# SSD chunk decay matrix: segment subtraction moved into the ScalarE Exp bias, with the clamp fused into the mask multiply

A Trainium2 kernel in Tile, reviewed for correctness before it was run.

## The reference

~~~python
import math
import jax, jax.numpy as jnp
from jax import lax
import numpy as np
D_MODEL = 1024
BATCH = 1
SEQ = 1024
DEPTH = 1
CHUNK = 64
N_MIXERS = 2
N_SSM_LAYERS = (DEPTH + N_MIXERS - 1) // N_MIXERS
N_ATTN_LAYERS = DEPTH // N_MIXERS
SSM_EXPAND = 2
SSM_D_INNER = SSM_EXPAND * D_MODEL
SSM_HEAD_DIM = 64
SSM_HEADS = SSM_D_INNER // SSM_HEAD_DIM
SSM_GROUPS = 8
SSM_HPG = SSM_HEADS // SSM_GROUPS
SSM_STATE = 128
SSM_CONV = 4
SSM_CONV_DIM = SSM_D_INNER + 2 * SSM_GROUPS * SSM_STATE
SSM_IN_DIM = SSM_D_INNER + SSM_CONV_DIM + SSM_HEADS
DIFF_HEAD_DIM = 64
DIFF_HEADS = D_MODEL // (2 * DIFF_HEAD_DIM)
DIFF_V_DIM = 2 * DIFF_HEAD_DIM
Q_BLOCK = 128
FF_DIM = 4 * D_MODEL
DEEPNORM_ALPHA = (2 * DEPTH) ** 0.25
DEEPNORM_BETA = (8 * DEPTH) ** -0.25
EPS = 1e-5
kernel_name = "hybrid_ssd_diffattn_deepnorm_adaln"
def layer_norm(x, g, b):
    xf = x.astype(jnp.float32)
    mu = jnp.mean(xf, axis=-1, keepdims=True)
    xc = xf - mu
    var = jnp.mean(xc * xc, axis=-1, keepdims=True)
    y = xc * lax.rsqrt(var + EPS) * g.astype(jnp.float32) + b.astype(jnp.float32)
    return y.astype(x.dtype)
def causal_depthwise_conv(x, w, b):
    k = w[:, None, :].astype(x.dtype)
    y = lax.conv_general_dilated(x, k, window_strides=(1,), padding=[(SSM_CONV - 1, 0)],
                                 dimension_numbers=("NWC", "WIO", "NWC"),
                                 feature_group_count=x.shape[-1])
    return y + b
def ssd_scan(xdt, a, bm, cm):
    bsz, s = xdt.shape[:2]
    nc = s // CHUNK
    X = xdt.reshape(bsz, nc, CHUNK, SSM_GROUPS, SSM_HPG, SSM_HEAD_DIM)
    A = a.reshape(bsz, nc, CHUNK, SSM_GROUPS, SSM_HPG)
    Bc = bm.reshape(bsz, nc, CHUNK, SSM_GROUPS, SSM_STATE)
    Cc = cm.reshape(bsz, nc, CHUNK, SSM_GROUPS, SSM_STATE)
    A_cs = jnp.cumsum(A, axis=2)
    causal = jnp.tril(jnp.ones((CHUNK, CHUNK), dtype=bool))[:, :, None, None]
    seg = A_cs[:, :, :, None] - A_cs[:, :, None, :]
    decay = jnp.exp(jnp.where(causal, seg, -jnp.inf))
    cb = jnp.einsum('bclgn,bcsgn->bclsg', Cc, Bc)
    y_diag = jnp.einsum('bclsgr,bcsgrp->bclgrp', cb[..., None] * decay, X)
    decay_states = jnp.exp(A_cs[:, :, -1:] - A_cs)
    states = jnp.einsum('bclgn,bclgrp->bcgrpn', Bc, X * decay_states[..., None])
    chunk_decay = jnp.exp(A_cs[:, :, -1])
    def step(h, inp):
        s_c, d_c = inp
        return d_c[..., None, None] * h + s_c, h
    h0 = jnp.zeros_like(states[:, 0])
    _, prev = lax.scan(step, h0, (jnp.moveaxis(states, 1, 0), jnp.moveaxis(chunk_decay, 1, 0)))
    prev = jnp.moveaxis(prev, 0, 1)
    y_off = jnp.einsum('bclgn,bcgrpn->bclgrp', Cc, prev) * jnp.exp(A_cs)[..., None]
    return (y_diag + y_off).reshape(bsz, s, SSM_GROUPS, SSM_HPG, SSM_HEAD_DIM)
def gated_rmsnorm(y, z, w):
    bsz, s, _ = y.shape
    g = (y.astype(jnp.float32) * jax.nn.silu(z.astype(jnp.float32)))
    g = g.reshape(bsz, s, SSM_GROUPS, SSM_D_INNER // SSM_GROUPS)
    g = g * lax.rsqrt(jnp.mean(g * g, axis=-1, keepdims=True) + EPS)
    return (g.reshape(bsz, s, SSM_D_INNER) * w.astype(jnp.float32)).astype(z.dtype)
def ssd_mixer(u, w_in, conv_w, conv_b, dt_bias, a_log, d_skip, norm_w, w_out):
    bsz, s, _ = u.shape
    zxbcdt = u @ w_in
    z = zxbcdt[..., :SSM_D_INNER]
    xbc = zxbcdt[..., SSM_D_INNER:SSM_D_INNER + SSM_CONV_DIM]
    dt = zxbcdt[..., SSM_D_INNER + SSM_CONV_DIM:]
    xbc = jax.nn.silu(causal_depthwise_conv(xbc, conv_w, conv_b))
    xs = xbc[..., :SSM_D_INNER].reshape(bsz, s, SSM_GROUPS, SSM_HPG, SSM_HEAD_DIM)
    bm = xbc[..., SSM_D_INNER:SSM_D_INNER + SSM_GROUPS * SSM_STATE].reshape(bsz, s, SSM_GROUPS, SSM_STATE)
    cm = xbc[..., SSM_D_INNER + SSM_GROUPS * SSM_STATE:].reshape(bsz, s, SSM_GROUPS, SSM_STATE)
    dt = jax.nn.softplus(dt.astype(jnp.float32) + dt_bias.astype(jnp.float32))
    dt = dt.reshape(bsz, s, SSM_GROUPS, SSM_HPG)
    a = -jnp.exp(a_log.astype(jnp.float32)).reshape(SSM_GROUPS, SSM_HPG)
    y = ssd_scan(xs * dt[..., None], dt * a, bm, cm)
    y = y + d_skip.reshape(SSM_GROUPS, SSM_HPG)[:, :, None] * xs
    y = gated_rmsnorm(y.reshape(bsz, s, SSM_D_INNER).astype(u.dtype), z, norm_w)
    return y @ w_out
def diff_attention(u, w_qkv, lq1, lk1, lq2, lk2, subln_w, w_out, lambda_init):
    bsz, s, _ = u.shape
    qkv = u @ w_qkv
    q = qkv[..., :D_MODEL].reshape(bsz, s, DIFF_HEADS, 2, DIFF_HEAD_DIM).transpose(0, 2, 3, 1, 4)
    k = qkv[..., D_MODEL:2 * D_MODEL].reshape(bsz, s, DIFF_HEADS, 2, DIFF_HEAD_DIM).transpose(0, 2, 3, 1, 4)
    v = qkv[..., 2 * D_MODEL:].reshape(bsz, s, DIFF_HEADS, DIFF_V_DIM).transpose(0, 2, 1, 3)
    lam = (jnp.exp(jnp.sum(lq1.astype(jnp.float32) * lk1.astype(jnp.float32)))
           - jnp.exp(jnp.sum(lq2.astype(jnp.float32) * lk2.astype(jnp.float32))) + lambda_init)
    scale = DIFF_HEAD_DIM ** -0.5
    nq = s // Q_BLOCK
    qb = q.reshape(bsz, DIFF_HEADS, 2, nq, Q_BLOCK, DIFF_HEAD_DIM).transpose(3, 0, 1, 2, 4, 5)
    key_chunk = jnp.arange(s) // CHUNK
    def block(args):
        q_blk, idx = args
        sc = jnp.einsum('bhiqd,bhikd->bhiqk', q_blk, k).astype(jnp.float32) * scale
        q_chunk = (idx * Q_BLOCK + jnp.arange(Q_BLOCK)) // CHUNK
        mask = key_chunk[None, :] <= q_chunk[:, None]
        p = jax.nn.softmax(jnp.where(mask, sc, -jnp.inf), axis=-1)
        attn = p[:, :, 0] - lam * p[:, :, 1]
        return jnp.einsum('bhqk,bhkv->bhqv', attn.astype(v.dtype), v)
    o = lax.map(block, (qb, jnp.arange(nq)))
    o = o.transpose(1, 2, 0, 3, 4).reshape(bsz, DIFF_HEADS, s, DIFF_V_DIM).astype(jnp.float32)
    o = o * lax.rsqrt(jnp.mean(o * o, axis=-1, keepdims=True) + EPS)
    o = o * subln_w.astype(jnp.float32) * (1.0 - lambda_init)
    o = o.transpose(0, 2, 1, 3).reshape(bsz, s, DIFF_HEADS * DIFF_V_DIM).astype(u.dtype)
    return o @ w_out
def sq_relu_mlp(u, w1, w2):
    h = jax.nn.relu(u @ w1)
    return (h * h) @ w2
def setup_inputs(seed: int = 0) -> dict:
    key = jax.random.key(seed)
    ks = jax.random.split(key, 32)
    f32 = jnp.float32
    def nrm(k, shape, s):
        return s * jax.random.normal(k, shape, f32)
    NS, NA = N_SSM_LAYERS, N_ATTN_LAYERS
    dt0 = jnp.exp(jax.random.uniform(ks[14], (NS, SSM_HEADS), f32, math.log(1e-3), math.log(1e-1)))
    dt_bias = dt0 + jnp.log(-jnp.expm1(-dt0))
    return {
        "x": nrm(ks[0], (BATCH, SEQ, D_MODEL), 1.0),
        "c": nrm(ks[1], (BATCH, D_MODEL), 1.0),
        "ada_w": nrm(ks[2], (DEPTH, D_MODEL, 6 * D_MODEL), 0.5 * D_MODEL ** -0.5),
        "ada_b": nrm(ks[3], (DEPTH, 6 * D_MODEL), 0.02),
        "ln1_g": 1.0 + nrm(ks[4], (DEPTH, D_MODEL), 0.02),
        "ln1_b": nrm(ks[5], (DEPTH, D_MODEL), 0.02),
        "ln2_g": 1.0 + nrm(ks[6], (DEPTH, D_MODEL), 0.02),
        "ln2_b": nrm(ks[7], (DEPTH, D_MODEL), 0.02),
        "mlp_w1": nrm(ks[8], (DEPTH, D_MODEL, FF_DIM), D_MODEL ** -0.5),
        "mlp_w2": nrm(ks[9], (DEPTH, FF_DIM, D_MODEL), DEEPNORM_BETA * FF_DIM ** -0.5),
        "ssm_w_in": nrm(ks[10], (NS, D_MODEL, SSM_IN_DIM), D_MODEL ** -0.5),
        "ssm_conv_w": nrm(ks[11], (NS, SSM_CONV, SSM_CONV_DIM), SSM_CONV ** -0.5),
        "ssm_conv_b": nrm(ks[12], (NS, SSM_CONV_DIM), 0.02),
        "ssm_dt_bias": dt_bias,
        "ssm_a_log": jnp.log(jax.random.uniform(ks[15], (NS, SSM_HEADS), f32, 1.0, 16.0)),
        "ssm_d": 1.0 + nrm(ks[16], (NS, SSM_HEADS), 0.02),
        "ssm_norm_w": 1.0 + nrm(ks[17], (NS, SSM_D_INNER), 0.02),
        "ssm_w_out": nrm(ks[18], (NS, SSM_D_INNER, D_MODEL), DEEPNORM_BETA * SSM_D_INNER ** -0.5),
        "attn_w_qkv": nrm(ks[19], (NA, D_MODEL, 3 * D_MODEL), D_MODEL ** -0.5),
        "attn_lq1": nrm(ks[20], (NA, DIFF_HEAD_DIM), 0.1),
        "attn_lk1": nrm(ks[21], (NA, DIFF_HEAD_DIM), 0.1),
        "attn_lq2": nrm(ks[22], (NA, DIFF_HEAD_DIM), 0.1),
        "attn_lk2": nrm(ks[23], (NA, DIFF_HEAD_DIM), 0.1),
        "attn_subln_w": 1.0 + nrm(ks[24], (NA, DIFF_V_DIM), 0.02),
        "attn_w_out": nrm(ks[25], (NA, D_MODEL, D_MODEL), DEEPNORM_BETA * D_MODEL ** -0.5),
    }
def reference(x, c, ada_w, ada_b, ln1_g, ln1_b, ln2_g, ln2_b, mlp_w1, mlp_w2,
              ssm_w_in, ssm_conv_w, ssm_conv_b, ssm_dt_bias, ssm_a_log, ssm_d,
              ssm_norm_w, ssm_w_out, attn_w_qkv, attn_lq1, attn_lk1, attn_lq2,
              attn_lk2, attn_subln_w, attn_w_out):
    cond = jax.nn.silu(c)
    for i in range(DEPTH):
        mods = (cond @ ada_w[i] + ada_b[i])[:, None, :]
        sh1, sc1, g1, sh2, sc2, g2 = jnp.split(mods, 6, axis=-1)
        h = x * (1 + sc1) + sh1
        j = i // N_MIXERS
        if i % N_MIXERS == 0:
            y = ssd_mixer(h, ssm_w_in[j], ssm_conv_w[j], ssm_conv_b[j], ssm_dt_bias[j],
                          ssm_a_log[j], ssm_d[j], ssm_norm_w[j], ssm_w_out[j])
        else:
            lambda_init = 0.8 - 0.6 * math.exp(-0.3 * i)
            y = diff_attention(h, attn_w_qkv[j], attn_lq1[j], attn_lk1[j], attn_lq2[j],
                               attn_lk2[j], attn_subln_w[j], attn_w_out[j], lambda_init)
        x = layer_norm(DEEPNORM_ALPHA * x + g1 * y, ln1_g[i], ln1_b[i])
        h = x * (1 + sc2) + sh2
        x = layer_norm(DEEPNORM_ALPHA * x + g2 * sq_relu_mlp(h, mlp_w1[i], mlp_w2[i]), ln2_g[i], ln2_b[i])
    return x
_first_inputs = setup_inputs
def setup_inputs(seed=0):
    import zlib
    import numpy as np
    out = dict(_first_inputs(seed))
    spreads = {}
    factors = {'ada_b': 2.981,
     'ln1_g': 7.842,
     'ln1_b': 7.336,
     'ln2_g': 7.484,
     'ln2_b': 7.851,
     'ssm_conv_b': 8.0,
     'ssm_d': 33.29,
     'ssm_norm_w': 27.517}
    for name, (base, spread) in spreads.items():
        noise = np.random.default_rng([zlib.crc32(name.encode()), seed]).standard_normal(out[name].shape)
        drawn = base * np.exp(spread * noise) if base else spread * noise
        out[name] = __import__('jax').numpy.asarray(drawn.astype(out[name].dtype))
    for name, factor in factors.items():
        out[name] = (out[name] * factor).astype(out[name].dtype)
    return out
_narrow_inputs = setup_inputs
def setup_inputs(seed=0):
    out = dict(_narrow_inputs(seed))
    wider = {'ln2_g': 3.01, 'ln2_b': 3.07, 'ssm_dt_bias': 4.31, 'ssm_a_log': 5.21, 'ssm_d': 3.34}
    for name, times in wider.items():
        mean = out[name].mean()
        out[name] = (mean + times * (out[name] - mean)).astype(out[name].dtype)
    return out
_drawn_inputs = setup_inputs
def setup_inputs(seed=0):
    import zlib
    import numpy as np
    out = dict(_drawn_inputs(seed))
    spreads = {}
    factors = {}
    for name, (base, spread) in spreads.items():
        noise = np.random.default_rng([zlib.crc32(name.encode()), seed]).standard_normal(out[name].shape)
        drawn = base * np.exp(spread * noise) if base else spread * noise
        out[name] = __import__('jax').numpy.asarray(drawn.astype(out[name].dtype))
    for name, factor in factors.items():
        out[name] = (out[name] * factor).astype(out[name].dtype)
    return out
~~~

## The kernel before

This version passed the check below.

~~~python
import math
from contextlib import ExitStack
import concourse.bass as bass
import concourse.tile as tile
from concourse import mybir
from concourse.masks import make_identity
from concourse._compat import with_exitstack
F32 = mybir.dt.float32
F32R = mybir.dt.float32r
AF = mybir.ActivationFunctionType
ALU = mybir.AluOpType
PSUM = bass.MemoryType.PSUM
DRAM = bass.MemoryType.DRAM
P = 128
D = 1024
S = 1024
KT = D // P
NG = 8
HPG = 4
NH = 32
HD = 64
DI = 2048
FF = 4096
NF = FF // P
C = 128
NC = S // C
ALPHA = 2.0 ** 0.25
EPS = 1e-5
@with_exitstack
def trunk(ctx: ExitStack, tc: tile.TileContext, a: dict, out: bass.AP):
    nc = tc.nc
    vec, act, pool, pe, sp = nc.vector, nc.scalar, nc.gpsimd, nc.tensor, nc.sync
    dram = ctx.enter_context(tc.tile_pool(name="dram", bufs=1, space=DRAM))
    y_dram = [dram.tile([P, S], F32, name=f"y_dram{k}", tag=f"y_dram{k}") for k in range(DI // P)]
    a_dram = dram.tile([NC * NH, C], F32, name="a_dram")
    con = ctx.enter_context(tc.tile_pool(name="con", bufs=1))
    def const(shape, name, dt=F32):
        return con.tile(shape, dt, name=name, tag=name)
    phA = ExitStack()
    ca = phA.enter_context(tc.tile_pool(name="ca", bufs=1, reuse_waits="tile"))
    def consta(shape, name, dt=F32):
        return ca.tile(shape, dt, name=name, tag=name)
    c_sb = consta([P, KT], "c_sb")
    act.dma_start(c_sb, a["c"])
    adab = consta([P, 6, KT], "adab")
    act.dma_start(adab, a["ada_b_cols"])
    ident = const([P, P], "ident")
    make_identity(nc, ident)
    ones = consta([P, P], "ones")
    vec.memset(ones, 1.0)
    ones_r = consta([P, P], "ones_r", F32R)
    vec.tensor_copy(ones_r, ones)
    triu = consta([P, P], "triu")
    pool.affine_select(triu, ones, pattern=[[1, P]], compare_op=ALU.is_ge, fill=0.0, base=0, channel_multiplier=-1)
    trils = consta([P, P], "trils")
    pool.affine_select(trils, ones, pattern=[[-1, P]], compare_op=ALU.is_ge, fill=0.0, base=-1, channel_multiplier=1)
    ii = consta([P, 2, NH], "ii")
    vec.memset(ii, 0.0)
    for i in range(4):
        rows = slice(i * NH, (i + 1) * NH)
        vec.tensor_copy(ii[rows, i // 2, :], ident[rows, rows])
    eps_c = const([P, 1], "eps_c")
    vec.memset(eps_c, EPS)
    csil = consta([P, KT], "csil")
    act.activation(csil, c_sb, AF.Silu)
    mod2 = const([P, 2, KT], "mod2")
    g1b = const([P, D], "g1b")
    g2b = const([P, D], "g2b")
    ln1c = const([P, 2, KT], "ln1c")
    h2s = const([P, KT], "h2s")
    h2b = const([P, KT], "h2b")
    psm = ctx.enter_context(tc.tile_pool(name="psm", bufs=2, space=PSUM))
    mod1 = consta([P, KT, 2], "mod1")
    convw = consta([P, 32, 4], "convw")
    convb = consta([P, 32], "convb")
    dcol = consta([P, DI // P], "dcol")
    nwcol = consta([P, DI // P], "nwcol")
    dtb = consta([P, NH], "dtb")
    nega = consta([P, NH], "nega")
    dt = consta([P, NC, NH], "dt")
    acs = consta([P, NC, NH], "acs")
    wend = consta([P, NC, NH], "wend")
    dcb = consta([P, NC, NH], "dcb")
    hp = phA.enter_context(tc.tile_pool(name="hp", bufs=1, reuse_waits="tile"))
    hh = hp.tile([P, KT, S], F32R, name="hh", tag="hh")
    hl = hp.tile([P, KT, S], F32R, name="hl", tag="hl")
    wp = phA.enter_context(tc.tile_pool(name="wp", bufs=2, reuse_waits="tile"))
    queue = {}
    def load_behind(dst, src, what="head"):
        with tc.issue_after(queue[what]):
            sp.dma_start(dst, src)
    def high(src, hi, eng):
        return (act.copy if eng is act else eng.tensor_copy)(hi, src)
    def low(src, hi, lo, eng):
        eng.tensor_tensor(lo, src, hi.bitcast(F32), op=ALU.subtract)
    def split(src, hi, lo, e_hi, e_lo):
        high(src, hi, e_hi)
        low(src, hi, lo, e_lo)
    def passes(xh, xl, wh, wl):
        return ((wh, xh), (wl, xh), (wh, xl))
    def load_w(t):
        raw = wp.tile([P, KT, P], F32, name="wraw", tag="wraw", bufs=4)
        load_behind(raw, a["w_in"][t])
        hi = wp.tile([P, KT, P], F32R, name="whi", tag="whi")
        lo = wp.tile([P, KT, P], F32R, name="wlo", tag="wlo")
        split(raw, hi, lo, act, pool)
        return hi, lo
    def proj(t):
        hi, lo = load_w(t)
        ps = psm.tile([P, 2, 512], F32, name="mm", tag="mm")
        for hf in range(2):
            ts = slice(hf * 512, hf * 512 + 512)
            for k in range(KT):
                for i, (w_, x_) in enumerate(((hi, hh), (lo, hh), (hi, hl))):
                    pe.matmul(ps[:, hf, :], lhsT=w_[:, k, :], rhs=x_[:, k, ts],
                              start=(k == 0 and i == 0), stop=(k == KT - 1 and i == 2))
        return ps
    def conv(ps, ct, dst, tmp=None):
        src = ps.rearrange("p a b -> p (a b)")
        if tmp is None:
            act.activation(dst, src, AF.Identity, scale=convw[:, ct, 3:4], bias=convb[:, ct:ct + 1])
        else:
            act.copy(tmp, src)
            src = tmp
            vec.tensor_scalar(dst, src, convw[:, ct, 3:4], convb[:, ct:ct + 1], op0=ALU.mult, op1=ALU.add)
        for j in range(1, 4):
            vec.scalar_tensor_tensor(dst[:, j:S], src[:, 0:S - j], convw[:, ct, 3 - j:4 - j], dst[:, j:S],
                                     op0=ALU.mult, op1=ALU.add)
        act.activation(dst, dst, AF.Silu)
    sbA = ExitStack()
    gp = sbA.enter_context(tc.tile_pool(name="gp", bufs=2, side="right", reuse_waits="tile"))
    hd = ExitStack()
    psh = hd.enter_context(tc.tile_pool(name="psh", bufs=1, space=PSUM))
    hdp = hd.enter_context(tc.tile_pool(name="hdp", bufs=2, reuse_waits="tile"))
    hring = gp.tile([P, 2, S], F32, name="hring", tag="zt", bufs=1)
    hps = [psm.tile([P, 2, 512], F32, name="mm", tag="mm") for _ in range(2)]
    hps.append(psh.tile([P, 2, 512], F32, name="mmh", tag="mmh"))
    pd = psh.tile([4 * NH, 512], F32, name="pd", tag="pd")
    def head_mod(j):
        ada = hdp.tile([P, KT, 2 * P], F32, name="ada", tag="ada", bufs=3)
        for q in range(4 if j == 0 else 1):
            n = 2 if j == 0 else KT
            sp.dma_start(ada[:, q * n:(q + 1) * n, :], a["ada_a"][j][:, q * n:(q + 1) * n, :])
        xt = hdp.tile([P, S], F32, name="xt", tag="xt", bufs=3)
        sp.dma_start(xt, a["xT"][j])
        wr = hdp.tile([P, 3 * P], F32, name="wr", tag="wr")
        queue["head"] = sp.dma_start(wr, a["w_head"][j]).ins
        if j == 2:
            sp.dma_start(convw, a["conv_w"])
            sp.dma_start(convb, a["conv_b"])
        if j == 0:
            wdr = gp.tile([P, KT, NH], F32, name="wdr", tag="Bt")
            sp.dma_start(wdr, a["w_dt"])
            wd = hdp.tile([P, KT, 6 * NH], F32R, name="wd", tag="wd", bufs=1)
            zeros = consta([P, 2 * NH], "zeros")
            vec.memset(zeros, 0.0)
            for q in (0, 4):
                vec.tensor_copy(wd[:, :, q * NH:(q + 2) * NH], zeros.unsqueeze(1).broadcast_to([P, KT, 2 * NH]))
            split(wdr, wd[:, :, 2 * NH:3 * NH], wd[:, :, 3 * NH:4 * NH], vec, vec)
            queue["wd"] = wd
        wh = hdp.tile([P, 3 * P], F32R, name="wh", tag="wh")
        wl = hdp.tile([P, 3 * P], F32R, name="wl", tag="wl")
        split(wr, wh, wl, act, pool)
        acc = hdp.tile([P, 2, 2 * P], F32, name="macc", tag="macc")
        for k in range(KT):
            av_ = acc[:, k % 2, :]
            if k < 2:
                vec.tensor_scalar(av_, ada[:, k, :], csil[:, k:k + 1], None, op0=ALU.mult)
            else:
                vec.scalar_tensor_tensor(av_, ada[:, k, :], csil[:, k:k + 1], av_, op0=ALU.mult, op1=ALU.add)
        pm = psh.tile([P, 2], F32, name="pm", tag="pm")
        parts = 2 if j < 4 else 1
        if parts == 1:
            vec.tensor_tensor(acc[:, 0, :], acc[:, 0, :], acc[:, 1, :], op=ALU.add)
        for i in range(2):
            for q in range(parts):
                mm_ = pe.matmul(pm[:, i:i + 1], lhsT=acc[:, q, i * P:(i + 1) * P], rhs=ones[:, 0:1],
                                start=(q == 0), stop=(q == parts - 1))
        queue["pm"] = mm_.ins
        vec.tensor_scalar(mod1[:, j, 0:1], pm[:, 0:1], adab[:, 1, j:j + 1], 1.0, op0=ALU.add, op1=ALU.add)
        vec.tensor_scalar(mod1[:, j, 1:2], pm[:, 1:2], adab[:, 0, j:j + 1], None, op0=ALU.add)
        hf32 = hring[:, j % 2, :]
        act.activation(hh[:, j, :], xt, AF.Identity, scale=mod1[:, j, 0:1], bias=mod1[:, j, 1:2])
        act.activation(hf32, xt, AF.Identity, scale=mod1[:, j, 0:1], bias=mod1[:, j, 1:2])
        low(hf32, hh[:, j, :], hl[:, j, :], vec if j % 2 == 0 or j == KT - 1 else pool)
        return wh, wl
    def head_mm(j, w, lo):
        wh, wl = w
        wd = queue["wd"]
        for n in range(3):
            for hf in range(2):
                ts = slice(hf * 512, hf * 512 + 512)
                for w_, x_ in (((wh, hl), ) if lo else ((wh, hh), (wl, hh))):
                    pe.matmul(hps[n][:, hf, :], lhsT=w_[:, n * P:(n + 1) * P], rhs=x_[:, j, ts],
                              start=(j == 0 and w_ is wh and not lo), stop=(j == KT - 1 and lo))
        for hf in range(2):
            pe.matmul(pd, lhsT=wd[:, j, (2 - 2 * hf) * NH:(6 - 2 * hf) * NH],
                      rhs=(hl if lo else hh)[:, j, hf * 512:hf * 512 + 512],
                      start=(j == 0 and not lo and hf == 0), stop=(j == KT - 1 and lo and hf == 1))
    w = head_mod(0)
    for j in range(KT):
        head_mm(j, w, False)
        nxt = head_mod(j + 1) if j + 1 < KT else None
        with tc.issue_after(queue["pm"]):
            head_mm(j, w, True)
        w = nxt
    load_behind(dcol[0:64, :], a["ssm_d"][0:1, :].partition_broadcast(64).squeeze(1))
    load_behind(dcol[64:128, :], a["ssm_d"][1:2, :].partition_broadcast(64).squeeze(1))
    load_behind(nwcol, a["norm_w"])
    sp.dma_start(dtb, a["dt_bias"].partition_broadcast(P).squeeze(1))
    sp.dma_start(nega, a["a_log"].partition_broadcast(P).squeeze(1))
    load_behind(ln1c, a["ln1_cols"])
    def new_group():
        return dict(
            B=gp.tile([P, S], F32, name="Bt", tag="Bt"),
            C=gp.tile([P, S], F32, name="Ct", tag="Ct"),
            x=gp.tile([P, 2, S], F32, name="xs", tag="xs"),
            y=[None, None],
        )
    groups = [new_group()]
    for ps, ct, dst in zip(hps, (16, 24, 0), (groups[0]["B"], groups[0]["C"], groups[0]["x"][:, 0, :])):
        conv(ps, ct, dst, hdp.tile([P, S], F32, name="ctmp", tag="ada", bufs=3))
    dtv = hdp.tile([4 * NH, 512], F32, name="dtv", tag="xt", bufs=3)
    act.copy(dtv, pd)
    pdt = psh.tile([P, NC, NH], F32, name="pdt", tag="pm")
    for c in range(NC):
        pe.matmul(pdt[:, c, :], lhsT=dtv[:, (c % 4) * C:(c % 4 + 1) * C], rhs=ii[:, c // 4, :], start=True, stop=True)
    scr = hdp.tile([P, 8, NC, NH], F32, name="scr", tag="ada", bufs=3)
    names = []
    def small(name):
        names.append(name)
        return scr[:, len(names) - 1]
    v = small("v")
    vec.tensor_tensor(v, pdt, dtb.unsqueeze(1).broadcast_to([P, NC, NH]), op=ALU.add)
    e = small("e")
    vec.scalar_tensor_tensor(e, v, -1.0, v, op0=ALU.mult, op1=ALU.max)
    act.activation(e, e, AF.Exp, scale=-1.0)
    den = small("den")
    vec.tensor_scalar(den, e, 2.0, None, op0=ALU.add)
    vec.reciprocal(den, den)
    vec.tensor_tensor(e, e, den, op=ALU.mult)
    s2 = small("s2")
    vec.tensor_tensor(s2, e, e, op=ALU.mult)
    pl = small("pl")
    vec.tensor_scalar(pl, s2, 1.0 / 15.0, None, op0=ALU.mult)
    for q in (13, 11, 9, 7, 5, 3):
        vec.scalar_tensor_tensor(pl, pl, 1.0 / q, s2, op0=ALU.add, op1=ALU.mult)
    vec.scalar_tensor_tensor(pl, pl, 1.0, e, op0=ALU.add, op1=ALU.mult)
    vec.tensor_scalar(v, v, 0.0, None, op0=ALU.max)
    vec.scalar_tensor_tensor(dt, pl, 2.0, v, op0=ALU.mult, op1=ALU.add)
    act.activation(nega, nega, AF.Exp)
    av = small("av")
    vec.scalar_tensor_tensor(av, dt, -1.0, nega.unsqueeze(1).broadcast_to([P, NC, NH]), op0=ALU.mult, op1=ALU.mult)
    avf = av.rearrange("p a b -> p (a b)")
    for lhs, dst, fn in ((triu, acs, AF.Copy), (trils, wend, AF.Exp), (ones, dcb, AF.Exp)):
        pa = psh.tile([P, NC * NH], F32, name="pa", tag="pm")
        pe.matmul(pa, lhsT=lhs, rhs=avf, start=True, stop=True)
        if fn == AF.Copy:
            vec.tensor_copy(dst.rearrange("p a b -> p (a b)"), pa)
        else:
            act.activation(dst.rearrange("p a b -> p (a b)"), pa, fn)
    acsf = acs.rearrange("p a b -> p (a b)")
    pat = psh.tile([P, 2, P], F32, name="pat", tag="pm")
    for i in range(2):
        pe.transpose(pat[:, i, :], acsf[:, i * P:(i + 1) * P], identity=ident)
    at = scr[:, 7].rearrange("p a b -> p (a b)").rearrange("p (i l) -> p i l", i=2)
    vec.tensor_copy(at, pat)
    sp.dma_start(a_dram.rearrange("(i p) l -> p i l", p=P), at)
    hd.close()
    ssp = sbA.enter_context(tc.tile_pool(name="ssp", bufs=2, reuse_waits="tile"))
    pss = sbA.enter_context(tc.tile_pool(name="pss", bufs=1, space=PSUM, reuse_waits="tile"))
    def ssd_chunk(g, c):
        G = groups[g]
        ts = slice(c * C, (c + 1) * C)
        hs = slice(g * HPG, (g + 1) * HPG)
        last = c == NC - 1
        if c % 4 == 0:
            G["y"][c // 4] = ssp.tile([P, 2, 512], F32, name="y", tag="y", bufs=3)
        yt = G["y"][c // 4]
        ar = ssp.tile([P, HPG, C], F32, name="ar", tag="ar")
        r0 = c * NH + g * HPG
        sp.dma_start(ar, a_dram[r0:r0 + HPG, :].partition_broadcast(P))
        px = pss.tile([P, 512], F32, name="px", tag="px")
        pe.transpose(px[:, 0:P], G["x"][:, 0, ts], identity=ident)
        pe.transpose(px[:, P:2 * P], G["x"][:, 1, ts], identity=ident)
        if not last:
            pe.transpose(px[:, 2 * P:3 * P], G["B"][:, ts], identity=ident)
        pe.matmul(px[:, 3 * P:4 * P], lhsT=G["B"][:, ts], rhs=G["C"][:, ts], start=True, stop=True)
        X = ssp.tile([P, HPG, HD], F32, name="X", tag="X")
        vec.tensor_tensor(X, px[:, 0:2 * P].rearrange("p (h d) -> p h d", h=HPG),
                          dt[:, c, hs].unsqueeze(2).broadcast_to([P, HPG, HD]), op=ALU.mult)
        cbm = ssp.tile([P, C], F32, name="cbm", tag="cbm")
        vec.tensor_tensor(cbm, px[:, 3 * P:4 * P], triu, op=ALU.mult)
        if not last:
            bt = ssp.tile([P, P], F32, name="bt", tag="bt")
            vec.tensor_copy(bt, px[:, 2 * P:3 * P])
            xd = ssp.tile([P, HPG, HD], F32, name="xd", tag="xd")
            vec.tensor_tensor(xd, X, wend[:, c, hs].unsqueeze(2).broadcast_to([P, HPG, HD]), op=ALU.mult)
        dec = ssp.tile([P, HPG, C], F32, name="dec", tag="dec")
        for h in range(HPG):
            vec.tensor_scalar(dec[:, h, :], ar[:, h, :], acs[:, c, g * HPG + h:g * HPG + h + 1], 0.0,
                              op0=ALU.subtract, op1=ALU.min)
        act.activation(dec, dec, AF.Exp)
        vec.tensor_tensor(dec, dec, cbm.unsqueeze(1).broadcast_to([P, HPG, C]), op=ALU.mult)
        if c > 0:
            ea = ssp.tile([P, HPG, C], F32, name="ea", tag="ea")
            act.activation(ea, ar, AF.Exp)
            pool.tensor_tensor(ea, ea, G["C"][:, ts].unsqueeze(1).broadcast_to([P, HPG, C]), op=ALU.mult)
        py = pss.tile([P, 2, C], F32, name="py", tag="py")
        H = G.get("H")
        for j in range(2):
            for i in range(2):
                h = 2 * j + i
                pe.matmul(py[i * HD:(i + 1) * HD, j, :], lhsT=X[:, h, :], rhs=dec[:, h, :],
                          start=True, stop=(c == 0))
            if c > 0:
                for i in range(2):
                    h = 2 * j + i
                    pe.matmul(py[i * HD:(i + 1) * HD, j, :], lhsT=H[:, h, :], rhs=ea[:, h, :],
                              start=False, stop=True)
        for j in range(2):
            o = (c % 4) * C
            vec.scalar_tensor_tensor(yt[:, j, o:o + C], G["x"][:, j, ts], dcol[:, 2 * g + j:2 * g + j + 1],
                                     py[:, j, :], op0=ALU.mult, op1=ALU.add)
        if not last:
            pst = pss.tile([P, HPG, HD], F32, name="pst", tag="pst")
            pe.matmul(pst.rearrange("p h d -> p (h d)"), lhsT=bt, rhs=xd.rearrange("p h d -> p (h d)"),
                      start=True, stop=True)
            hn = ssp.tile([P, HPG, HD], F32, name="hn", tag="hn")
            if c == 0:
                vec.tensor_copy(hn, pst)
            else:
                vec.tensor_tensor(hn, H, dcb[:, c, hs].unsqueeze(2).broadcast_to([P, HPG, HD]), op=ALU.mult)
                vec.tensor_tensor(hn, hn, pst, op=ALU.add)
            G["H"] = hn
    def gate(g, T):
        G = groups[g]
        yt = G["y"][T]
        ts = slice(T * 512, T * 512 + 512)
        gt = yt
        pool.tensor_tensor(gt, yt, G["z"][:, :, ts], op=ALU.mult)
        s0 = ssp.tile([P, 512], F32, name="s0", tag="s0")
        s1 = ssp.tile([P, 512], F32, name="s1", tag="s1")
        act.activation(s0, gt[:, 0, :], AF.Square)
        sq = act.activation(s1, gt[:, 1, :], AF.Square)
        with tc.issue_after(sq.ins):
            act.preload_act_table_set("natural_log_exp_and_others")
        vec.tensor_tensor(s0, s0, s1, op=ALU.add)
        sh = ssp.tile([P, 512], F32R, name="sh", tag="sh")
        sl = ssp.tile([P, 512], F32R, name="sl", tag="sl")
        split(s0, sh, sl, vec, vec)
        pr = pss.tile([P, 512], F32, name="pr", tag="pr")
        pe.matmul(pr, lhsT=ones_r, rhs=sh, start=True, stop=False)
        pe.matmul(pr, lhsT=ones_r, rhs=sl, start=False, stop=True)
        m = ssp.tile([P, 512], F32, name="m", tag="s1")
        vec.tensor_scalar(m, pr, 1.0 / 256.0, EPS, op0=ALU.mult, op1=ALU.add)
        r = ssp.tile([P, 512], F32, name="r", tag="sl")
        act.activation(r, m, AF.Ln)
        act.activation(r, r, AF.Exp, scale=-0.5)
        q = ssp.tile([P, 512], F32, name="q", tag="s0")
        act.activation(q, r, AF.Square)
        vec.tensor_tensor(q, m, q, op=ALU.mult)
        vec.scalar_tensor_tensor(r, q, 3.0, r, op0=ALU.subtract, op1=ALU.mult)
        for j in range(2):
            vec.scalar_tensor_tensor(gt[:, j, :], gt[:, j, :], nwcol[:, 2 * g + j:2 * g + j + 1], r,
                                     op0=ALU.mult, op1=ALU.mult)
            sp.dma_start(y_dram[2 * g + j][:, ts], gt[:, j, :])
    def mods_block(b):
        acc = ssp.tile([P, 512], F32, name="mac", tag="mac", bufs=1)
        for kq in range(4):
            ad = ssp.tile([P, 2, 512], F32, name="adr", tag="adr", bufs=1)
            sp.dma_start(ad, a["ada_r"][b, kq])
            for i in range(2):
                k = kq * 2 + i
                if k == 0:
                    vec.tensor_scalar(acc, ad[:, 0, :], csil[:, 0:1], None, op0=ALU.mult)
                else:
                    vec.scalar_tensor_tensor(acc, ad[:, i, :], csil[:, k:k + 1], acc, op0=ALU.mult, op1=ALU.add)
        pm = pss.tile([P, 512], F32, name="pmr", tag="pr")
        if b < 4:
            for i in range(4):
                pe.matmul(pm[:, i:i + 1], lhsT=acc[:, i * P:(i + 1) * P], rhs=ones[:, 0:1], start=True, stop=True)
            w, o = b // 2, (b % 2) * 4
            vec.tensor_tensor(mod2[:, w, o:o + 4], pm[:, 0:4], adab[:, 3 + w, o:o + 4], op=ALU.add)
        else:
            pe.matmul(pm, lhsT=ones, rhs=acc, start=True, stop=True)
            dst = (g1b if b < 6 else g2b)[:, (b % 2) * 512:(b % 2) * 512 + 512]
            vec.tensor_tensor(dst, pm, dst, op=ALU.add)
    load_behind(g1b, a["ada_b_rows"][0:1, :].partition_broadcast(P).squeeze(1))
    load_behind(g2b, a["ada_b_rows"][1:2, :].partition_broadcast(P).squeeze(1))
    vec.tensor_scalar(nwcol, nwcol, -0.5, None, op0=ALU.mult)
    def emit_z(g, j):
        if j == 0:
            groups[g]["z"] = gp.tile([P, 2, S], F32, name="zt", tag="zt", bufs=1)
        ps = proj(2 * g + j)
        act.activation(groups[g]["z"][:, j, :], ps.rearrange("p a b -> p (a b)"), AF.Silu)
    work = []
    def pop(n):
        for _ in range(min(n, len(work))):
            work.pop(0)()
    debt = 0.0
    slots = []
    for g in range(NG):
        slots += [("B", g, 0), ("C", g, 0), ("x", g, 0), ("x", g, 1)]
        if g > 0:
            slots += [("z", g - 1, 0), ("z", g - 1, 1)]
    slots += [("z", NG - 1, 0), ("z", NG - 1, 1)]
    slots = slots[3:]
    for n, (kind, g, j) in enumerate(slots):
        if kind == "B":
            groups.append(new_group())
        if kind == "z":
            emit_z(g, j)
            if j == 1:
                work += [lambda g=g: gate(g, 0), lambda g=g: gate(g, 1)]
        else:
            base = {"B": 32 + g, "C": 40 + g, "x": 16 + 2 * g + j}[kind]
            ps = proj(base)
            conv(ps, base - 16, groups[g]["x"][:, j, :] if kind == "x" else groups[g][kind])
            if kind == "x" and j == 1:
                work += [lambda g=g, c=c: ssd_chunk(g, c) for c in range(NC)]
        if n % 5 == 0 and n // 5 < 8:
            mods_block(n // 5)
        debt += 2.0 if g == NG - 1 else 10.0 / 6.0
        pop(int(debt))
        debt -= int(debt)
    pop(len(work))
    sbA_close = sbA.close
    sbA_close()
    phA.close()
    ps2 = ctx.enter_context(tc.tile_pool(name="ps2", bufs=2, space=PSUM, reuse_waits="tile"))
    per = ctx.enter_context(tc.tile_pool(name="per", bufs=1, side="right", reuse_waits="tile"))
    h2h = per.tile([P, KT, S], F32R, name="h2h", tag="h2h")
    h2l = per.tile([P, KT, S], F32R, name="h2l", tag="h2l")
    res = per.tile([P, NC, D], F32, name="res", tag="res")
    def rstd_of(pl_, var, n, nm):
        m = pl_.tile([P, n], F32, name="rm" + nm, tag="rm" + nm)
        vec.tensor_scalar(m, var, EPS, None, op0=ALU.add)
        r = pl_.tile([P, n], F32, name="rr" + nm, tag="rr" + nm)
        act.activation(r, m, AF.Ln)
        act.activation(r, r, AF.Exp, scale=-0.5)
        q = pl_.tile([P, n], F32, name="rq" + nm, tag="rq" + nm)
        vec.tensor_tensor(q, r, r, op=ALU.mult)
        vec.tensor_tensor(q, q, m, op=ALU.mult)
        vec.tensor_scalar(q, q, -0.5, 1.5, op0=ALU.mult, op1=ALU.add)
        vec.tensor_tensor(r, r, q, op=ALU.mult)
        return r
    lnp = ctx.enter_context(tc.tile_pool(name="lnp", bufs=1, reuse_waits="tile"))
    lg = lnp.tile([P, D], F32, name="lg", tag="lg")
    lbb = lnp.tile([P, D], F32, name="lbb", tag="lbb")
    ob = ExitStack()
    ob_pool = ob.enter_context(tc.tile_pool(name="ob", bufs=2, side="right", reuse_waits="tile"))
    yp0 = ExitStack()
    yp0_pool = yp0.enter_context(tc.tile_pool(name="yp0", bufs=1, reuse_waits="tile"))
    vec.scalar_tensor_tensor(h2s, mod2[:, 1, :], 1.0, ln1c[:, 0, :], op0=ALU.add, op1=ALU.mult)
    vec.scalar_tensor_tensor(h2b, mod2[:, 1, :], 1.0, ln1c[:, 1, :], op0=ALU.add, op1=ALU.mult)
    vec.tensor_tensor(h2b, h2b, mod2[:, 0, :], op=ALU.add)
    def ln1(T, sts):
        mv = lnp.tile([P, 4, 2], F32, name="mv", tag="mv")
        for t in range(4):
            vec.bn_aggr(mv[:, t, :], sts[t].rearrange("p a b -> p (a b)"))
        r = rstd_of(lnp, mv[:, :, 1], 4, "1")
        for t in range(4):
            row = res[:, T * 4 + t, :]
            vec.tensor_scalar(row, row, mv[:, t, 0:1], r[:, t:t + 1], op0=ALU.subtract, op1=ALU.mult)
        ts = slice(T * 512, T * 512 + 512)
        for k in range(KT):
            if k % 2 == 0:
                pt = ps2.tile([P, 2, 512], F32, name="mm2", tag="mm2")
            for t in range(4):
                pe.transpose(pt[:, k % 2, t * P:(t + 1) * P], res[:, T * 4 + t, k * P:(k + 1) * P], identity=ident)
            h2 = lnp.tile([P, 512], F32, name="h2", tag="h2", bufs=2)
            act.activation(h2, pt[:, k % 2, :], AF.Identity, scale=h2s[:, k:k + 1], bias=h2b[:, k:k + 1])
            queue["h2"] = high(h2, h2h[:, k, ts], vec).ins
            low(h2, h2h[:, k, ts], h2l[:, k, ts], vec if k % 2 == 0 else pool)
    def residual(T):
        for t in range(4):
            row = res[:, T * 4 + t, :]
            vec.tensor_tensor(row, row, lg, op=ALU.mult)
            vec.tensor_tensor(row, row, lbb, op=ALU.add)
    KL = 2
    def y_tiles(T, k, yp):
        if T == 1 and k < KT:
            return h2h[:, k, 512:1024], h2l[:, k, 512:1024]
        return [yp.tile([P, 512], F32R, name=f"y{i}_{k}", tag=f"y{i}_{k}") for i in range(2)]
    def out_pass(T, Dh, yt, yp, sts):
        ds_ = slice(Dh * 512, Dh * 512 + 512)
        po = [psm.tile([P, 2, 512], F32, name="mm", tag="mm") if Dh == 0 else
              ps2.tile([P, 2, 512], F32, name="mm2", tag="mm2") for _ in range(2)]
        ws = []
        for k in range(16):
            wr = ob_pool.tile([P, 512], F32, name="owr", tag="owr", bufs=3)
            queue["w"] = sp.dma_start(wr, a["w_out"][k][:, ds_]).ins
            if Dh == 0:
                yr = ob_pool.tile([P, 512], F32, name="yr", tag="yr")
                sp.dma_start(yr, y_dram[k][:, T * 512:T * 512 + 512])
            wh = ob_pool.tile([P, 512], F32R, name="owh", tag="owh", bufs=3)
            wl = ob_pool.tile([P, 512], F32R, name="owl", tag="owl", bufs=3)
            hi_eng = vec if T == 0 and Dh == 0 and k < 3 else act
            if T == 1 and Dh == 1:
                vec.tensor_tensor(wr, wr, g1b[:, ds_], op=ALU.mult)
            high(wr, wh, hi_eng)
            if Dh == 0:
                yt.append(y_tiles(T, k, yp))
                first = high(yr, yt[k][0], hi_eng)
            if hi_eng is vec:
                with tc.issue_after(first.ins):
                    low(wr, wh, wl, vec)
            else:
                low(wr, wh, wl, pool)
            if Dh == 0:
                low(yr, yt[k][0], yt[k][1], vec)
            ws.append((wh, wl))
            ks = [k] if k < 16 - KL else range(16 - KL, 16) if k == 15 else []
            for t in range(4):
                sl = slice(t * P, (t + 1) * P)
                for k_ in ks:
                    (wh_, wl_), (yh_, yl_) = ws[k_], yt[k_]
                    for i, (l_, r_) in enumerate(((yh_, wh_), (yh_, wl_), (yl_, wh_))):
                        pe.matmul(po[t // 2][:, t % 2, :], lhsT=l_[:, sl], rhs=r_,
                                  start=(k_ == 0 and i == 0), stop=(k_ == 15 and i == 2))
            if Dh == 0 and k % 4 == 0:
                t = T * 4 + k // 4
                load_behind(res[:, t, :], a["x"][t], "w")
        for t in range(4):
            tm = po[t // 2][:, t % 2, :]
            if not (T == 1 and Dh == 1):
                tm = ob_pool.tile([P, 512], F32, name="tm", tag="tm", bufs=2)
                vec.tensor_tensor(tm, po[t // 2][:, t % 2, :], g1b[:, ds_], op=ALU.mult)
            row = res[:, T * 4 + t, ds_]
            vec.scalar_tensor_tensor(row, row, ALPHA, tm, op0=ALU.mult, op1=ALU.add)
            if Dh == 0:
                sts.append(lnp.tile([P, 2, 6], F32, name="st1", tag="st1", bufs=8))
            vec.bn_stats(sts[t][:, Dh, :], row)
    yt, sts = [], []
    out_pass(0, 0, yt, yp0_pool, sts)
    out_pass(0, 1, yt, yp0_pool, sts)
    load_behind(lg, a["ln_rows"][0:1, :].partition_broadcast(P).squeeze(1), "w")
    load_behind(lbb, a["ln_rows"][1:2, :].partition_broadcast(P).squeeze(1), "w")
    vec.tensor_scalar(lg, lg, ALPHA, None, op0=ALU.mult)
    vec.tensor_scalar(lbb, lbb, ALPHA, None, op0=ALU.mult)
    yp0.close()
    mpa = ctx.enter_context(tc.tile_pool(name="mpa", bufs=2, reuse_waits="tile"))
    def load1(f):
        w1r = mpa.tile([P, KT, P], F32, name="w1r", tag="w1r")
        sp.dma_start(w1r, a["w1"][f])
        wh = mpa.tile([P, KT, P], F32R, name="w1h", tag="w1h")
        wl = mpa.tile([P, KT, P], F32R, name="w1l", tag="w1l")
        split(w1r, wh, wl, act, pool)
        return wh, wl
    ln1(0, sts)
    residual(0)
    with tc.tile_pool(name="yp1", bufs=1, reuse_waits="tile") as yp1:
        yt, sts = [], []
        out_pass(1, 0, yt, yp1, sts)
        w1s = [load1(0), load1(1)]
        out_pass(1, 1, yt, yp1, sts)
    ob.close()
    mp = ctx.enter_context(tc.tile_pool(name="mp", bufs=2, reuse_waits="tile"))
    u = {}
    w2 = {}
    def load2(f, eng=vec):
        w2r = mp.tile([P, D], F32, name="w2r", tag="w2r")
        sp.dma_start(w2r, a["w2"][f])
        eng.tensor_tensor(w2r, w2r, g2b, op=ALU.mult)
        if f < NF - 1:
            w2h = mp.tile([P, D], F32R, name="w2h", tag="w2h", bufs=3)
            w2l = mp.tile([P, D], F32R, name="w2l", tag="w2l", bufs=3)
        else:
            w2h = mpa.tile([P, D], F32R, name="w1h", tag="w1h")
            w2l = mpa.tile([P, D], F32R, name="w1l", tag="w1l")
        split(w2r, w2h, w2l, act, pool)
        w2[f] = (w2h, w2l)
    def up(f, w1, halves):
        wh, wl = w1
        n = len(halves)
        ps = psm.tile([P, 2, 512], F32, name="mm", tag="mm")
        for hf in halves:
            ts = slice(hf * 512, hf * 512 + 512)
            for k in range(KT):
                for i, (w_, x_) in enumerate(((wh, h2h), (wl, h2h), (wh, h2l))):
                    pe.matmul(ps[:, hf, :], lhsT=w_[:, k, :], rhs=x_[:, k, ts],
                              start=(k == 0 and i == 0), stop=(k == KT - 1 and i == 2))
        if halves[0] == 0:
            pl_, tg = (mp, ("uh", "ul")) if f < NF - 1 else (mpa, ("w1h", "w1l"))
            u[f] = [pl_.tile([P, S], F32R, name=t_, tag=t_, bufs=3 if f < NF - 1 else 2) for t_ in tg]
        r = mp.tile([P, S], F32, name="r", tag="r")
        cs = slice(halves[0] * 512, halves[-1] * 512 + 512)
        act.activation(r[:, cs], ps[:, halves[0]:halves[-1] + 1, :].rearrange("p a b -> p (a b)"), AF.Relu)
        early = halves == (0,)
        if early:
            act.activation(r[:, cs], r[:, cs], AF.Square)
        else:
            vec.tensor_tensor(r[:, cs], r[:, cs], r[:, cs], op=ALU.mult)
        split(r[:, cs], u[f][0][:, cs], u[f][1][:, cs], act, pool if early else vec)
    def down(fs, toks, final=False):
        for t in toks:
            sl = slice(t * P, (t + 1) * P)
            po = ps2.tile([P, 2, 512], F32, name="mm2", tag="mm2")
            last = final and t == NC - 1
            pos = [po[:, 0, :], (ps2.tile([P, 2, 512], F32, name="mm2", tag="mm2") if last else po)[:, 1, :]]
            row = res[:, t, :]
            steps = [(f, Dh) for f in fs for Dh in range(2)]
            if last:
                steps.sort(key=lambda s_: s_[1])
            if final:
                st = mp.tile([P, 2, 6], F32, name="st2", tag="st2")
            for f, Dh in steps:
                (uh, ul), (w2h, w2l) = u[f], w2[f]
                ds_ = slice(Dh * 512, Dh * 512 + 512)
                for i, (l_, r_) in enumerate(((uh, w2h), (uh, w2l), (ul, w2h))):
                    pe.matmul(pos[Dh], lhsT=l_[:, sl], rhs=r_[:, ds_],
                              start=(f == fs[0] and i == 0), stop=(f == fs[-1] and i == 2))
                if last and f == fs[-1]:
                    vec.tensor_tensor(row[:, ds_], row[:, ds_], pos[Dh], op=ALU.add)
                    vec.bn_stats(st[:, Dh, :], row[:, ds_])
            if not last:
                vec.tensor_tensor(row, row, po.rearrange("p a b -> p (a b)"), op=ALU.add)
            if final:
                if not last:
                    for i in range(2):
                        vec.bn_stats(st[:, i, :], row[:, i * 512:(i + 1) * 512])
                mv = mp.tile([P, 2], F32, name="mv2", tag="mv2")
                vec.bn_aggr(mv, st.rearrange("p a b -> p (a b)"))
                r = rstd_of(mp, mv[:, 1:2], 1, "2")
                parts = [slice(0, 512), slice(512, D)] if last else [slice(0, D)]
                if t % 2 == 0 and t < 6:
                    mr = mp.tile([P, 1], F32, name="mr", tag="mr")
                    vec.scalar_tensor_tensor(mr, mv[:, 0:1], -1.0, r, op0=ALU.mult, op1=ALU.mult)
                    act.activation(row, row, AF.Identity, scale=r, bias=mr)
                    pool.tensor_tensor(row, row, lg, op=ALU.mult)
                    pool.tensor_tensor(row, row, lbb, op=ALU.add)
                    sp.dma_start(out[t], row)
                elif t < 6:
                    vec.scalar_tensor_tensor(row, row, mv[:, 0:1], lg, op0=ALU.subtract, op1=ALU.mult)
                    act.activation(row, row, AF.Copy, scale=r)
                    pool.tensor_tensor(row, row, lbb, op=ALU.add)
                    sp.dma_start(out[t], row)
                else:
                    for q in parts:
                        vec.scalar_tensor_tensor(row[:, q], row[:, q], mv[:, 0:1], lg[:, q],
                                                 op0=ALU.subtract, op1=ALU.mult)
                    for q in parts:
                        vec.scalar_tensor_tensor(row[:, q], row[:, q], r, lbb[:, q], op0=ALU.mult, op1=ALU.add)
                        sp.dma_start(out[t][:, q], row[:, q])
    def load(f):
        w = load1(f)
        load2(f)
        return w
    both, lo4, hi4 = (0, 1), range(4), range(4, 8)
    ln1(1, sts)
    load2(0, pool)
    load2(1, pool)
    up(0, w1s[0], (0,))
    up(1, w1s[1], (0,))
    down((0, 1), lo4)
    up(0, w1s[0], (1,))
    up(1, w1s[1], (1,))
    residual(1)
    sp.dma_start(lg, a["ln_rows"][2:3, :].partition_broadcast(P).squeeze(1))
    sp.dma_start(lbb, a["ln_rows"][3:4, :].partition_broadcast(P).squeeze(1))
    up(2, load(2), both)
    down((0, 1), hi4)
    for f in range(3, NF):
        up(f, load(f), both)
        if f % 2 == 0 and f < NF - 2:
            down((f - 2, f - 1), range(NC))
    down((NF - 4, NF - 3, NF - 2, NF - 1), range(NC), final=True)
def kernel(**inputs):
    import numpy as np
    import concourse.bacc as _bacc
    import concourse.tile as _tile
    from concourse import mybir as _mybir
    from concourse.bass_utils import run_bass_kernel_spmd as _run
    g = {k: np.asarray(v) for k, v in inputs.items()}
    x = g["x"][0]
    ada_w, ada_b = g["ada_w"][0], g["ada_b"][0].reshape(6, D)
    aw = ada_w.reshape(KT, P, 6, D)
    ada_a = aw[:, :, [1, 0], :].reshape(KT, P, 2, KT, P).transpose(3, 1, 0, 2, 4).reshape(KT, P, KT, 2 * P)
    ada_r = aw[:, :, [3, 4, 2, 5], :].reshape(4, 2, P, 8, 512).transpose(3, 0, 2, 1, 4)
    w_in = g["ssm_w_in"][0]
    wt = w_in[:, :6144].reshape(KT, P, 48, P).transpose(2, 1, 0, 3)
    arrays = {
        "xT": x.T.reshape(KT, P, S),
        "x": x.reshape(NC, P, D),
        "c": g["c"][0].reshape(KT, P).T,
        "ada_a": ada_a,
        "ada_r": ada_r,
        "ada_b_cols": ada_b.reshape(6, KT, P).transpose(2, 0, 1),
        "ada_b_rows": ada_b[[2, 5]],
        "w_in": wt,
        "w_head": wt[[32, 40, 16]].transpose(2, 1, 0, 3).reshape(KT, P, 3 * P),
        "w_dt": w_in[:, 6144:].reshape(KT, P, NH).transpose(1, 0, 2),
        "conv_w": g["ssm_conv_w"][0].reshape(4, 32, P).transpose(2, 1, 0),
        "conv_b": g["ssm_conv_b"][0].reshape(32, P).T,
        "ssm_d": g["ssm_d"][0].reshape(16, 2).T,
        "norm_w": g["ssm_norm_w"][0].reshape(16, P).T,
        "dt_bias": g["ssm_dt_bias"][0].reshape(1, NH),
        "a_log": g["ssm_a_log"][0].reshape(1, NH),
        "w_out": g["ssm_w_out"][0].reshape(16, P, D),
        "ln1_cols": np.stack([g["ln1_g"][0], g["ln1_b"][0]]).reshape(2, KT, P).transpose(2, 0, 1),
        "ln_rows": np.stack([g["ln1_g"][0], g["ln1_b"][0], g["ln2_g"][0], g["ln2_b"][0]]),
        "w1": g["mlp_w1"][0].reshape(KT, P, NF, P).transpose(2, 1, 0, 3),
        "w2": g["mlp_w2"][0].reshape(NF, P, D),
    }
    nc = _bacc.Bacc("TRN2", target_bir_lowering=False, num_devices=1)
    feeds, aps = {}, {}
    for name, arr in arrays.items():
        arr = np.ascontiguousarray(arr)
        feeds[f"in_{name}_dram"] = arr
        aps[name] = nc.dram_tensor(f"in_{name}_dram", arr.shape, _mybir.dt.from_np(arr.dtype), kind="ExternalInput").ap()
    out = nc.dram_tensor("out_0_dram", (NC, P, D), F32, kind="ExternalOutput").ap()
    with _tile.TileContext(nc, schedule_with_timeline_sim=True) as tc:
        trunk(tc, aps, out)
    r = _run(nc, [feeds], core_ids=[0])
    return r.results[0]["out_0_dram"].reshape(1, S, D)
~~~

## The change

The change takes work off VectorE in `ssd_chunk`. The negated cumulative decay is kept once in a new table `nacs`, so each head's `exp(ar - acs)` becomes a single ScalarE activation with a per-partition bias. The clamp moves after the exponential, as a minimum with 1, and is fused with the multiply by the causally masked `cbm` in one `scalar_tensor_tensor`. Four VectorE subtractions per chunk disappear and the decay matrix should come out the same.

~~~diff
--- before.py
+++ after.py
@@ -78,8 +78,9 @@
     dtb = consta([P, NH], "dtb")
     nega = consta([P, NH], "nega")
     dt = consta([P, NC, NH], "dt")
     acs = consta([P, NC, NH], "acs")
+    nacs = consta([P, NC, NH], "nacs")
     wend = consta([P, NC, NH], "wend")
     dcb = consta([P, NC, NH], "dcb")
     hp = phA.enter_context(tc.tile_pool(name="hp", bufs=1, reuse_waits="tile"))
     hh = hp.tile([P, KT, S], F32R, name="hh", tag="hh")
@@ -259,8 +260,9 @@
             vec.tensor_copy(dst.rearrange("p a b -> p (a b)"), pa)
         else:
             act.activation(dst.rearrange("p a b -> p (a b)"), pa, fn)
     acsf = acs.rearrange("p a b -> p (a b)")
+    vec.tensor_scalar(nacs.rearrange("p a b -> p (a b)"), acsf, -1.0, None, op0=ALU.mult)
     pat = psh.tile([P, 2, P], F32, name="pat", tag="pm")
     for i in range(2):
         pe.transpose(pat[:, i, :], acsf[:, i * P:(i + 1) * P], identity=ident)
     at = scr[:, 7].rearrange("p a b -> p (a b)").rearrange("p (i l) -> p i l", i=2)
@@ -297,12 +299,10 @@
             xd = ssp.tile([P, HPG, HD], F32, name="xd", tag="xd")
             vec.tensor_tensor(xd, X, wend[:, c, hs].unsqueeze(2).broadcast_to([P, HPG, HD]), op=ALU.mult)
         dec = ssp.tile([P, HPG, C], F32, name="dec", tag="dec")
         for h in range(HPG):
-            vec.tensor_scalar(dec[:, h, :], ar[:, h, :], acs[:, c, g * HPG + h:g * HPG + h + 1], 0.0,
-                              op0=ALU.subtract, op1=ALU.min)
-        act.activation(dec, dec, AF.Exp)
-        vec.tensor_tensor(dec, dec, cbm.unsqueeze(1).broadcast_to([P, HPG, C]), op=ALU.mult)
+            act.activation(dec[:, h, :], ar[:, h, :], AF.Exp, bias=nacs[:, c, g * HPG + h:g * HPG + h + 1])
+        vec.scalar_tensor_tensor(dec, dec, 1.0, cbm.unsqueeze(1).broadcast_to([P, HPG, C]), op0=ALU.min, op1=ALU.mult)
         if c > 0:
             ea = ssp.tile([P, HPG, C], F32, name="ea", tag="ea")
             act.activation(ea, ar, AF.Exp)
             pool.tensor_tensor(ea, ea, G["C"][:, ts].unsqueeze(1).broadcast_to([P, HPG, C]), op=ALU.mult)
~~~

## The check

The check is the build for the chip, then a run in the instruction-level simulator with its race detector on. The run must end, and the outputs must be finite and agree with the reference within bounds. The ways it can end:

A. it passes
B. a data race: two accesses to the same memory (SBUF, PSUM or DRAM) that nothing orders, a PSUM bank conflict among them
C. a semaphore race: a wait that different increments can meet, or an increment or clear that is not ordered with a wait and can change what the wait sees
D. deadlock or hang: instructions wait on each other for ever, whether the build finds the cycle, the simulator stops, or the run times out
E. NaN or inf turns up in an output or on the way
F. wrong values: finite, but they differ from the reference by more than the check allows
G. a read of memory that was never written or still holds another tile's data, or an access out of bounds
H. the build refuses the kernel: no space, an operand or instruction that the hardware rules do not allow, or a check of the builder such as low-precision accumulation
I. the chip stops the program with an error

## The review, before the run

**Space.** `nacs = consta([P, NC, NH], "nacs")` costs 8·32·4 = 1024 bytes per partition in `ca`, which stays open through all of phase A. The Trainium skill's SBUF page gives about 208 KiB usable per partition on trn2, or 212,992 bytes. The pools open together while the head runs, in bytes per partition with small tiles rounded to 32, are:

- `con`: ident 512, g1b and g2b 8192, the rest 224. Total 8928.
- `ca` before the change: four 512-byte matrices, `ii` 256, `convw` 512, four 1024-byte tables, `zeros` 256, the rest 832. Total 8000, and 9024 with `nacs`.
- `hp`: `hh` and `hl`. Total 65,536.
- `wp`: `wraw` 4·4096, `whi` and `wlo` 2·4096 each. Total 32,768.
- `gp`: `zt` 8192, `Bt` 8192, `Ct` 8192, `xs` 16,384. Total 40,960.
- `hdp`: `ada` 3·8192, `xt` 3·4096, `wr`, `wh` and `wl` 3·3072, `wd` 6144, `macc` 4096. Total 56,320.

The sum was 212,512, which left 480 bytes. It is now 213,536, which is 544 bytes over.

Nothing in the diff gives space back. The removed `tensor_scalar` wrote into `dec`, which remains. `hd.close()` comes after `nacs` is written, and `wp` and `gp` are opened before `hdp`, so no pool can move out of the way.

Other phases support the 208 KiB limit. The scan phase was 211,488, with `ssp` at 55,296. The `yp0` phase is 212,320. The MLP phase is about 210,720. All were packed just below the limit. After the change the scan phase comes to 212,512 and would still fit, so the head phase is the one that fails. The remaining doubt is whether the allocator reserves `wp` during the head, since its first tile is made later. The reuse of `ada`, `xt`, `Bt` and `zt` for head scratch suggests that it does.

**Numerics.** If the kernel builds, this is the next suspicion. `dec` holds `exp(acs[l] - acs[s])` with s on partitions. Below the causal line (l < s) the argument is positive.

The old code clamped before the exponential with `op1=ALU.min` against 0.0. The new code clamps afterwards. With `ssm_a_log` widened 5.21 times about a mean near 1.96, the decay rate can reach about exp(6.2), roughly 490. With `ssm_dt_bias` widened 4.31 times, dt can reach about 5. A chunk is 128 tokens, so a product of only 0.7 per token passes the fp32 overflow point near 88.7. Several heads will exceed it, and Exp then gives inf in masked entries.

The arithmetic afterwards is safe: `op0=ALU.min` turns inf into 1, and the zeros in `cbm` remove it. The outputs would be finite and right, but an inspection of intermediates would see inf.

On and above the diagonal the values agree. The ScalarE page describes scale and bias as one single-rounding fused multiply-add, so `ar + nacs` equals the former subtraction. `nacs` is an exact negation, and the diagonal gives exactly 0.

**Ordering.** `nacs` is written once by VectorE from `acsf` after the `acs` copy, and read by ScalarE as a bias. Tile tracks both tiles. `dec` is written by four activations on disjoint slices, updated in place by VectorE, and then read by matmul. Its two slots are unchanged. No PSUM bank or queue is touched.

**Shapes and operands.** The bias slice `nacs[:, c, g * HPG + h:g * HPG + h + 1]` is `[P, 1]` fp32. The fused operation has one immediate, and both inputs are 128-partition fp32 SBUF tensors starting at partition 0. The broadcast of `cbm` is the same as before. Every element of `nacs` is written before use.

**Hang.** No new slot cycle appears, since `nacs` has its own tag and a single slot.

The `consta` line for `nacs` deserves the least trust.

A 0.07, B 0.01, C 0.005, D 0.01, E 0.14, F 0.015, G 0.005, H 0.74, I 0.005

Forecast: H

## The result

The version was refused by the build.

~~~text
ValueError: Not enough space for pool "hdp" with 55 kb per partition, max_allocated=0 in MemoryType.SB. There was 54.3125 kb per partition left
  Pool allocated at kernel.py:135
  line 714, in kernel: trunk(tc, aps, out)
~~~

## The repair

A later version passed the same check. Against the failing version:

~~~diff
--- before.py
+++ after.py
@@ -79,7 +79,6 @@
     nega = consta([P, NH], "nega")
     dt = consta([P, NC, NH], "dt")
     acs = consta([P, NC, NH], "acs")
-    nacs = consta([P, NC, NH], "nacs")
     wend = consta([P, NC, NH], "wend")
     dcb = consta([P, NC, NH], "dcb")
     hp = phA.enter_context(tc.tile_pool(name="hp", bufs=1, reuse_waits="tile"))
@@ -261,7 +260,6 @@
         else:
             act.activation(dst.rearrange("p a b -> p (a b)"), pa, fn)
     acsf = acs.rearrange("p a b -> p (a b)")
-    vec.tensor_scalar(nacs.rearrange("p a b -> p (a b)"), acsf, -1.0, None, op0=ALU.mult)
     pat = psh.tile([P, 2, P], F32, name="pat", tag="pm")
     for i in range(2):
         pe.transpose(pat[:, i, :], acsf[:, i * P:(i + 1) * P], identity=ident)
@@ -300,8 +298,9 @@
             vec.tensor_tensor(xd, X, wend[:, c, hs].unsqueeze(2).broadcast_to([P, HPG, HD]), op=ALU.mult)
         dec = ssp.tile([P, HPG, C], F32, name="dec", tag="dec")
         for h in range(HPG):
-            act.activation(dec[:, h, :], ar[:, h, :], AF.Exp, bias=nacs[:, c, g * HPG + h:g * HPG + h + 1])
-        vec.scalar_tensor_tensor(dec, dec, 1.0, cbm.unsqueeze(1).broadcast_to([P, HPG, C]), op0=ALU.min, op1=ALU.mult)
+            act.activation(dec[:, h, :], ar[:, h, :], AF.Relu, scale=-1.0, bias=acs[:, c, g * HPG + h:g * HPG + h + 1])
+        act.activation(dec, dec, AF.Exp, scale=-1.0)
+        vec.tensor_tensor(dec, dec, cbm.unsqueeze(1).broadcast_to([P, HPG, C]), op=ALU.mult)
         if c > 0:
             ea = ssp.tile([P, HPG, C], F32, name="ea", tag="ea")
             act.activation(ea, ar, AF.Exp)
~~~

## Which parts matter

Each of these was run through the same check:

- only the part of the repair at lines 264 to 264 (from `vec.tensor_scalar(nacs.rearrange("p a b -> p (a b)"), acsf, -1.0, None`) of the failing version: was refused by the build, as before
- only the part of the repair at lines 303 to 304 (from `act.activation(dec[:, h, :], ar[:, h, :], AF.Exp, bias=nacs[:, c, g * `) of the failing version: was refused by the build, as before
- the repair without its part at lines 82 to 82 (from `nacs = consta([P, NC, NH], "nacs")`) of the failing version: was refused by the build, as before

## Why

The line at fault is `nacs = consta([P, NC, NH], "nacs")`. It adds a tag of 8·32·4 = 1024 bytes per partition to the pool `ca`, which was opened with `bufs=1` and stays open until `phA.close()`. The head pool `hdp` must fit beside it.

The message says `Not enough space for pool "hdp" with 55 kb per partition` and `There was 54.3125 kb per partition left`. The 55 kb is the sum of the tags in `hdp`, in bytes:

- `ada` 3·8192 = 24,576
- `xt` 3·4096 = 12,288
- `wr`, `wh`, `wl` at two slots of 1536 each, 9216 together
- `wd` 6144
- `macc` 2·2048 = 4096

That is 56,320 bytes. What was left is 54.3125·1024 = 55,616 bytes, so the pool is 704 bytes short. Without `nacs` the space left would be 56,640 bytes, which is 320 more than `hdp` needs. The version before the change had that margin and passed.

The other open pools are `con` 8928, `ca` 9024, `hp` 65,536, `wp` 32,768 and `gp` 40,960, or 157,216 bytes in all. Adding the 55,616 left gives 212,832. That agrees with `wp` and `gp` being reserved in full during the head, although the first tile of `wp` is made after the head, in `load_w`.

The repair removes the declaration, and that returns the 1024 bytes. The runs of parts show that the rest of the repair does not:

- With the rest of the repair in place but the declaration kept, the build refused as before. No line writes or reads `nacs` in that version, so the `tile()` call alone is enough to enlarge the pool.
- Removing only the `vec.tensor_scalar(nacs...)` line was refused, as was replacing only the lines in `ssd_chunk`. Both versions keep the declaration.

The declaration was not removed alone in any run shown. The remaining lines would then name an undefined variable, so the other two parts of the repair have to go with it. They free no space themselves.

The new lines in `ssd_chunk` do without a negated table. `AF.Relu` with `scale=-1.0` and bias `acs` gives max(acs − ar, 0). `AF.Exp` with `scale=-1.0` then gives exp(min(ar − acs, 0)), which is what the version before computed. This cures the fault: the memory is no longer asked for, and no check is bypassed.

The repair also puts the clamp back before the exponential. Whether the failing form, with Exp first and `op0=ALU.min` after it, would have passed the finiteness check is not settled, because the build never got past the space test. Also unsettled are the 160 bytes between 212,832 and the 212,992 that 208 KiB would give.

## On a chip

No program was built, so nothing could reach a chip; the refusal enforces a capacity limit and does not report an error in execution. The limit reflects real memory: the Trainium skill's SBUF page gives 224 KiB of active SRAM per partition on trn2, with 16 KiB of it set aside for DMA descriptors. What a kernel forced past that budget would do is not run.

## The review in hindsight

The review was right, and the deciding step was to add up every pool open at the same time as `hdp`, including `wp` and `gp`, and compare the sum with about 208 KiB. Its figure of 56,320 bytes for `hdp` is exactly the 55 kb of the message. It also saw that removing the `tensor_scalar` calls frees nothing, because `dec` remains.

Its doubt about whether `wp` is reserved before its first tile is answered by the message: the space left fits only if it is.

One small flaw is in the margin. The review wrote "544 bytes over", while the message implies 704. Its margin before the change, 480 bytes, was really 320. The 160 bytes did not alter the verdict here, but a tile of 400 bytes would have been judged wrongly.

Its numeric suspicion about inf in masked entries was neither confirmed nor refuted by any run.

## What to carry to other kernels

When a change adds a tile to a long-lived pool, add up all pools open together at the tightest phase of the kernel, each tag times its `bufs`, and not only the phase that uses the new tile. Here 1 KiB meant for the scan stopped the head's pool from fitting. A tile that is declared and never used still costs its space, as the run with only the declaration kept shows. Leave a few hundred bytes of doubt in such a sum, because a hand count can miss small amounts.
